# A change to a kernel

A Trainium2 kernel in Tile. Each change is traced through the code before it is run; then its result is given, and at the end why.

## The inputs

From the reference program:

~~~python
D_MODEL = 1024
BATCH = 1
SEQ = 512
DEPTH = 1
N_META = 16
ATTN_HEADS = 4
ATTN_HEAD_DIM = 64
ATTN_VALUE_DIM = 2 * ATTN_HEAD_DIM
ATTN_WIDTH = ATTN_HEADS * ATTN_VALUE_DIM
CONV_WIDTH = D_MODEL - ATTN_WIDTH
CONV_K = 3
MIX_WIDTH = ATTN_WIDTH + CONV_WIDTH
IN_PROJ_WIDTH = 3 * ATTN_WIDTH + 3 * CONV_WIDTH
N_EXPERTS = 16
EC_CAPACITY_FACTOR = 2
D_FF_EXPERT = 2 * D_MODEL
ROPE_THETA = 10000.0
Q_BLOCK = 128
NORM_EPS = 1e-6
DEPTH_2 = 2
CHUNK = 64
N_MEM = 256
N_A_LAYERS = DEPTH_2 // 2
N_B_LAYERS = DEPTH_2 - N_A_LAYERS
EPS = 1e-6
M_HEADS = 4
M_HEAD_DIM = D_MODEL // M_HEADS
M_WIDTH = M_HEADS * M_HEAD_DIM
CONV_W = 4
B_HEADS = 8
QK_NOPE = 128
QK_ROPE = 64
QK_HEAD = QK_NOPE + QK_ROPE
V_HEAD = 128
B_WIDTH = B_HEADS * V_HEAD
Q_LORA = 384
KV_LORA = 256
MEM_HEADS = 4
MEM_HEAD_DIM = 128
MEM_WIDTH = MEM_HEADS * MEM_HEAD_DIM
A_IN = 2 * M_WIDTH + 3 * M_WIDTH + 2 * M_HEADS + 2 * MEM_WIDTH
B_IN = Q_LORA + B_WIDTH + 2 * MEM_WIDTH
A_MIX = M_WIDTH + MEM_WIDTH
def setup_inputs(seed=0):
    out = dict(first_inputs(seed))
    for name, value in second_inputs(seed + 1).items():
        if name != "x":
            out[name + "_2"] = value
    return out
def setup_inputs(seed=0):
    import zlib
    import numpy as np
    out = dict(_drawn_inputs(seed))
    spreads = {}
    factors = {'lambda_q1': 8.0,
     'attn_subln_g': 4.578,
     'ffn_norm_g': 4.658,
     'a_norm_2': 6.581,
     'a_conv_b_2': 64.0,
     'a_ig_bias_2': 200.0,
     'a_h_norm_2': 8.0,
     'b_norm_2': 8.0,
     'b_q_lat_norm_2': 8.0,
     'b_q_gain_2': 8.0,
     'kv_norm_2': 8.0,
     'kv_lat_norm_2': 8.0,
     'k_gain_2': 8.0,
     'mem_norm_2': 8.0,
     'mem_q_gain_2': 8.0,
     'mem_k_gain_2': 8.0}
    for name, (base, spread) in spreads.items():
        noise = np.random.default_rng([zlib.crc32(name.encode()), seed]).standard_normal(out[name].shape)
        drawn = base * np.exp(spread * noise) if base else spread * noise
        out[name] = __import__('jax').numpy.asarray(drawn.astype(out[name].dtype))
    for name, factor in factors.items():
        out[name] = (out[name] * factor).astype(out[name].dtype)
    return out
~~~

## The kernel

This version passes the check below. Parts that the changes do not touch are left out, as marked.

~~~python
import math
from contextlib import ExitStack, nullcontext
import numpy as np
import concourse.bass as bass
import concourse.tile as tile
from concourse import mybir
F32 = mybir.dt.float32
F32R = mybir.dt.float32r
BF16 = mybir.dt.bfloat16
I32 = mybir.dt.int32
AF = mybir.ActivationFunctionType
OP = mybir.AluOpType
# ... lines 13 to 15 left out
L = 528
# ... lines 17 to 23 left out
def consts():
    p = np.arange(128)
    out = {}
    out["c_ident"] = np.eye(128, dtype=np.float32)
    inv = (10000.0 ** (-np.arange(0, 64, 2, dtype=np.float64) / 64)).astype(np.float32)
    ang = (np.arange(L, dtype=np.float32)[None, :] * inv[p % 32][:, None]).astype(np.float32)
    sgn = np.where((p // 32) % 2 == 0, -1.0, 1.0).astype(np.float32)[:, None]
    out["c_rope"] = np.stack([np.cos(ang), np.sin(ang) * sgn], 1).astype(np.float32)
    pos = np.zeros((128, 2, 5), np.float32)
    for t, (m, c0) in enumerate(XT):
        n = c0 + np.arange(m)
        pos[:m, 0, t], pos[:m, 1, t] = n // 16 * 16, n % 16
    slot = np.broadcast_to(np.arange(1, CAP + 1, dtype=np.float32), (128, CAP))
    sel = np.zeros((128, 4), np.float32)
    for h in range(4):
        sel[[h, 4 + h], h] = 1.0
    ntri = np.where(p[None, :] > p[:, None], -1e30, 0.0).astype(np.float32)
    low = np.where((p >= 4) & (p < 8), -1.0, 0.0).astype(np.float32)[:, None]
    out["c_mask"] = np.concatenate([sel, ntri, low], 1)
    bm = np.where((p[:, None] < 64) & (p[None, :] >= 64), -1e30, 0.0)
    out["c_bmisc"] = np.concatenate([np.broadcast_to(inv, (128, 32)), bm], 1).astype(np.float32)
    out["c_iota"] = np.arange(128, dtype=np.float32)[None, :]
    out["c_misc"] = np.concatenate([pos.reshape(128, 10), slot], 1).astype(np.float32)
    return out
class Kern:
    def __init__(self, ctx, tc, A, dbg):
        self.ctx, self.tc, self.A, self.dbg = ctx, tc, A, dbg
# ... lines 51 to 53 left out
        self.cst = ctx.enter_context(tc.tile_pool(name="cst", bufs=1))
        self.wp = ctx.enter_context(tc.tile_pool(name="wp", bufs=1))
# ... lines 56 to 64 left out
    def load_vecs(self, pool):
        nc, A = self.nc, self.A
        srcs = {"cw": A["conv_w"][0] if "conv_w" in A else None, "sg": A.get("attn_subln_g"),
# ... lines 68 to 70 left out
                "kg": A["k_gain_2"][None, 0:128], "qg": A["b_q_gain_2"][:, 0:128]}
# ... lines 72 to 83 left out
    def vecs(self, ps):
        pt = self.t(ps, [128, 512], F32, "T", 2)
        self.nc.tensor.transpose(pt[:, :128], self.vrows, self.ident)
# ... lines 87 to 94 left out
    def t(self, pool, shape, dt=F32, name=None, bufs=None):
        self.n += 1
        kw = {} if bufs is None else {"bufs": bufs}
        return pool.tile(shape, dt, name=name or f"t{self.n}", **kw)
# ... lines 99 to 104 left out
        src, shape, pool, bufs, gain = self.queue[i][:5]
# ... lines 106 to 182 left out
    def tp(self, out, src, ident):
        i = self.nc.tensor.transpose(out, src, ident)
# ... lines 185 to 190 left out
    def rsqrt(self, pool, v, name):
# ... lines 192 to 195 left out
        nc.vector.tensor_single_scalar(y.bitcast(I32), v.bitcast(I32), 1, op=OP.logical_shift_right)
        nc.vector.tensor_scalar(y.bitcast(I32), y.bitcast(I32), -1.0, float(0x5f3759df), op0=OP.mult, op1=OP.add)
        nc.vector.tensor_scalar_mul(v, v, -0.5)
        for _ in range(3):
            nc.vector.tensor_mul(t, y, y)
            nc.vector.tensor_mul(t, t, v)
            nc.vector.scalar_tensor_tensor(y, t, 1.5, y, op0=OP.add, op1=OP.mult)
        return y
    def rstd(self, pool, ms, n, name):
        p, k = ms.shape
        v = self.t(pool, [128, k], F32, name + "v", 2)[:p]
        self.nc.vector.tensor_scalar(v, ms, 1.0 / n, EPS, op0=OP.mult, op1=OP.add)
        return self.rsqrt(pool, v, name)
    def rsqrt_s(self, pool, v, name):
# ... lines 210 to 216 left out
        nc.vector.scalar_tensor_tensor(y, t, 1.5, y, op0=OP.add, op1=OP.mult)
        return y
    def rstd_a(self, pool, ms, n, name):
# ... lines 220 to 223 left out
        nc.vector.tensor_scalar(v, ms, 1.0 / n, EPS, op0=OP.mult, op1=OP.add)
# ... lines 225 to 227 left out
        nc.vector.scalar_tensor_tensor(y, t, 1.5, y, op0=OP.add, op1=OP.mult)
# ... lines 229 to 240 left out
def chain(*gs_):
    for g in gs_:
        yield from g
# ... lines 244 to 246 left out
def interleave(*gens):
    st = [[g, float(c), 0.0] for g, c in gens]
    while st:
        s = min(st, key=lambda e: e[2] / e[1])
        try:
            s[2] += next(s[0])
        except StopIteration:
            st.remove(s)
def run_gen(g):
    for _ in g:
        pass
def block1(K):
    nc, tc, A = K.nc, K.tc, K.A
    cst = K.cst
    nc.scalar.preload_act_table_set("natural_log_exp_and_others")
    ident = K.t(cst, [128, 128], F32, "ident")
    nc.scalar.dma_start(ident, A["c_ident"])
    K.ident = ident
    K.eps = K.t(cst, [128, 1], F32, "eps")
# ... lines 266 to 289 left out
    nc.sync.dma_start(g_bc, A["mix_norm_g"].to_broadcast([128, D]))
# ... lines 291 to 318 left out
    for t in (0, 1, 4, 2, 3):
# ... lines 320 to 326 left out
        for hf in range(2):
            pt = K.t(ps, [128, 4, 128], F32, "T", 2)
            for c in range(4):
                cc = 4 * hf + c
                nc.tensor.transpose(pt[:, c, :m], hn[:m, cc * 128:(cc + 1) * 128], ident[:m, :m])
# ... lines 332 to 351 left out
        for cs in HALF:
# ... lines 353 to 391 left out
    def gen_conv(pair):
# ... lines 393 to 399 left out
        for j in range(2):
# ... lines 401 to 407 left out
            nc.vector.scalar_tensor_tensor(cv, u[:, 1:L + 1], wj[:, 1:2], cv, op0=OP.mult, op1=OP.add)
            nc.vector.scalar_tensor_tensor(cv, u[:, 2:L + 2], wj[:, 2:3], cv, op0=OP.mult, op1=OP.add)
# ... lines 410 to 417 left out
    def gen_attn(h):
# ... lines 419 to 421 left out
        def trans(a, t):
            m, c0 = XT[t]
            pt = K.t(ps, [128, 4, 128], F32, "T", 2)
            for kt in range(4):
                nc.tensor.transpose(pt[:, kt, :m], a[:m, XT[kt][1]:XT[kt][1] + 128], ident[:m, :m])
            K.split(aT[0][:, :, c0:c0 + m], aT[1][:, :, c0:c0 + m], pt[:, :, :m])
            if t == 4:
                pt = K.t(ps, [128, 4, 128], F32, "T", 2)
                nc.tensor.transpose(pt[:16, 0, :16], a[:16, 0:16], ident[:16, :16])
                split_m(slice(0, 16), pt[:16, 0, :16])
        pend = None
        for t in (4, 0, 1, 2, 3):
# ... lines 434 to 437 left out
            for i in range(2):
                s = K.t(ps, [128, 2, 512], F32, "S", 2)
# ... lines 440 to 450 left out
            nc.vector.scalar_tensor_tensor(es[0][:m], es[1][:m], rs[:m, 1:2], es[0][:m], op0=OP.mult, op1=OP.add)
# ... lines 452 to 460 left out
        for t in range(4):
            nc.tensor.transpose(pt[:16, t], am[:, t], ident)
        split_m(slice(16, L), pt[:16].rearrange("p a b -> p (a b)"))
        yield 900
        o = K.t(ps, [128, 2, 512], F32, "S", 2)
        hs = slice(h * 128, h * 128 + 128)
        for hf, cs in enumerate(HALF):
# ... lines 468 to 477 left out
        for cs in HALF:
# ... lines 479 to 487 left out
        nc.vector.scalar_tensor_tensor(y, t, -3.0, y, op0=OP.add, op1=OP.mult)
        nc.vector.tensor_mul(mixed[:, h], mixed[:, h], y)
        yield 900
    run_gen(chain(gen_qk(0, "q"), gen_qk(0, "k")))
    lamv = K.t(p, [128, 4, 64], F32, "lamv")
    for i, n in enumerate(("lambda_q1", "lambda_q2", "lambda_k1", "lambda_k2")):
        nc.gpsimd.dma_start(lamv[:, i], A[n].to_broadcast([128, 64]))
# ... lines 495 to 501 left out
    lam_init = 0.8 - 0.6 * math.exp(0.0)
# ... lines 503 to 505 left out
    interleave((chain(*(gen_attn(h) for h in range(4))), 60000),
               (chain(gen_qk(1, "q"), gen_qk(1, "k"), gen_v(1), gen_conv(0), gen_conv(1)), 100000))
# ... lines 508 to 510 left out
    K.p_pa = pa_b1
    route(K, mixed, pa)
def route(K, mixed, pa):
    nc, tc, A, ident = K.nc, K.tc, K.A, K.ident
    K.p_pm = tc.tile_pool(name="pm", bufs=1, side="right", reuse_waits="tile")
    K.pm = K.p_pm.__enter__()
    K.p_x1 = tc.tile_pool(name="ex1", bufs=1, side="right", reuse_waits="tile")
    K.pools["ex1"] = K.p_x1.__enter__()
    K.n0 = len(K.queue)
# ... lines 520 to 526 left out
    K.hn_d = nc.dram_tensor("hn_d", [L, D], F32, kind="Internal").ap()
    K.acc_d = nc.dram_tensor("acc_d", [L, D], F32, kind="Internal").ap()
    K.xs = [K.t(K.pm, [128, D], F32, f"x{t}") for t in range(4)]
# ... lines 530 to 533 left out
    K.iota = K.t(K.pm, [CAP, 128], F32, "iota")
    nc.sync.dma_start(K.iota, A["c_iota"].to_broadcast([CAP, 128]))
    g_bc = K.t(p, [128, D], F32, "g_bc")
    nc.sync.dma_start(g_bc, A["ffn_norm_g"].to_broadcast([128, D]))
    wr = K.t(p, [128, 8, NE], F32, "wr")
    nc.sync.dma_start(wr, A["w_router"][0].rearrange("(c p) e -> p c e", p=128))
    nc.gpsimd.tensor_tensor(wr, wr, K.v("fg")[:, :, None].to_broadcast([128, 8, NE]), op=OP.mult)
# ... lines 541 to 546 left out
    nc.gpsimd.tensor_copy(identr, ident[:96, :96])
    for i in range(2):
        nc.gpsimd.tensor_copy(aux[:, :, :, i], misc[:, 5 * i:5 * i + 5][:, :, None].to_broadcast([128, 5, NE]))
# ... lines 550 to 581 left out
    def router(t):
        m, c0 = XT[t]
        hT = K.t(p, [128, 8, 128], F32, "hnT", 2)
        for hf in range(2):
            pt = K.t(ps, [128, 4, 128], F32, "T", 2)
            for c in range(4):
                cc = 4 * hf + c
                nc.tensor.transpose(pt[:, c, :m], h[t][:, cc * 128:(cc + 1) * 128], ident[:m, :m])
# ... lines 590 to 605 left out
        nc.tensor.transpose(lt[:m, :NE], ls[:, :m], ident[:16, :16])
# ... lines 607 to 613 left out
        at = K.t(ps, [128, 512], F32, "Ra")
        nc.tensor.transpose(at[:16, :m], ex[:m], ident[:m, :m])
# ... lines 616 to 620 left out
    K.mr_d = nc.dram_tensor("mr_d", [2, 128, 2, 512], F32, kind="Internal").ap()
    K.mk_d = nc.dram_tensor("mk_d", [2, 128, 4, 256], F32, kind="Internal").ap()
    K.mv_d = nc.dram_tensor("mv_d", [2, 128, 2, 512], F32, kind="Internal").ap()
# ... lines 624 to 633 left out
        K.hold = hi if n == 0 else None
        w = K.w_get()
        K.hold = None
        for tiles in ((4, 0, 1), (2, 3)):
# ... lines 638 to 655 left out
    K.p_pe = tc.tile_pool(name="ex", bufs=1, reuse_waits="tile")
# ... lines 657 to 659 left out
    one1 = K.t(pb, [16, 1], F32, "one")
    nc.gpsimd.memset(one1, 1.0)
    one = one1.to_broadcast([16, L])
# ... lines 663 to 674 left out
    gt, cs = K.t(pc, [16, L], F32, "gt"), K.t(pc, [16, L], F32, "cs")
    nc.vector.tensor_scalar(gt, cur, -1.0, None, op0=OP.is_equal)
    nc.vector.tensor_tensor_scan(cs, one, gt, 0.0, op0=OP.mult, op1=OP.add)
    nc.vector.tensor_mul(cs, cs, gt)
    st = K.t(ps, [128, 512], F32, "R")
    for t in range(5):
        m, c0 = XT[t]
        nc.tensor.transpose(st[:m, t * NE:(t + 1) * NE], cs[:, c0:c0 + m], ident[:16, :16])
# ... lines 683 to 686 left out
    for t in range(5):
        m, c0 = XT[t]
        oh = K.t(pc, [128, NE, CAP], BF16, f"oh{t}")
        K.hold = nc.vector.tensor_tensor(oh[:m], misc[:m, 10:10 + CAP][:, None, :].to_broadcast([m, NE, CAP]),
                                sl[:m, t][:, :, None].to_broadcast([m, NE, CAP]), op=OP.is_equal)
# ... lines 692 to 710 left out
    K.idx = K.t(K.pm, [CAP, NE], I32, "idx")
    K.gate = K.t(K.pm, [CAP, NE], F32, "gate")
# ... lines 713 to 716 left out
    K.fi = K.t(K.pm, [CAP, 4, NE], F32, "fi")
    K.first = gather(K, 0)
    K.n_first = (K.n0 + K.n1, K.n0 + K.n1 + 2)
    nc.vector.tensor_add(K.gate, xs[:, :, 3], xs[:, :, 4])
    nc.vector.tensor_add(K.gate, K.gate, xs[:, :, 2])
    for t in range(4):
        nc.vector.tensor_scalar(K.fi[:, t], xs[:, :, 0], -float(NM + 128 * t), None, op0=OP.add)
# ... lines 724 to 730 left out
        hold, K.hold = K.hold, None if j < 2 else K.hold
        w = K.w_get(1 if j < 3 else 0, K.ring)
        K.hold = hold
# ... lines 734 to 743 left out
def mem_load(K, gain, mt):
    K.nc.sync.dma_start(gain, K.A["mem_norm_2"][None, :].to_broadcast([128, D]))
    for t in range(2):
        K.nc.sync.dma_start(mt[t], K.A["mem_2"][0, 128 * t:128 * t + 128])
def mem_norm(K, p, gain, mt, ms, junk=None):
    junk = junk or K.t(p, [128, D], BF16, "junk")
    K.nc.scalar.activation(junk, mt, AF.Square, accum_out=ms)
    r = K.rstd(p, ms[:, :], D, "rs")
    K.nc.scalar.activation(mt, mt, AF.Copy, scale=r)
    K.nc.gpsimd.tensor_tensor(mt, mt, gain, op=OP.mult)
def mem_keys(K, p, l, mks):
    nc, A = K.nc, K.A
    gk = K.t(p, [128, 2, 128], F32, "mkg")
    nc.sync.dma_start(gk[:, 0], A["mem_k_gain_2"][l:l + 1].to_broadcast([128, 128]))
    nc.sync.dma_start(gk[:, 1], A["mem_q_gain_2"][l:l + 1].to_broadcast([128, 128]))
# ... lines 759 to 768 left out
    nc.gpsimd.tensor_tensor(mk, mk, r[:, :, None].to_broadcast([128, 8, 128]), op=OP.mult)
    nc.gpsimd.tensor_tensor(mk, mk, gk[:, 0:1].to_broadcast([128, 8, 128]), op=OP.mult)
    yield 0
def mem_keysT(K, p, ps, l, mk):
    nc = K.nc
    for t in range(2):
        mkT = K.t(p, [128, 4, 128], F32, "m_raw", 2)
        pt = K.t(ps, [128, 4, 128], F32, "T", 2)
        for i in range(4):
            nc.tensor.transpose(pt[:, i], mk[:, 4 * t + i], K.ident)
# ... lines 779 to 782 left out
    A = K.A
# ... lines 784 to 794 left out
    slots = [(K.wp, 2)] * 2 + [("ex1", K.r1)] * K.r1
    for i, (a, s) in enumerate(mem(0)):
        K.stream([(a, s, *slots[i % len(slots)], None, "pool")])
    slots = slots[4:] + slots[:4]
    slots += [("pa:" + t, 1) for t in ("h10", "h11", "h00", "h01", "mx1", "mx0")] + [("ex2", K.r2)] * K.r2
    K.ring = len(slots)
# ... lines 801 to 807 left out
    cur, level, at = slots, 0, 0
# ... lines 809 to 814 left out
        at = (at + 1) % len(cur)
def gather(K, e, xg=None):
    if e < K.ne:
        K.xg = K.t(K.pools["ex"], [CAP, D], F32, "xg") if xg is None else xg
        return K.nc.gpsimd.indirect_dma_start(out=K.xg, out_offset=None, in_=K.hn_d,
                                       in_offset=bass.IndirectOffsetOnAxis(ap=K.idx[:, e:e + 1], axis=0))
def experts(K):
    nc, tc, A, ident = K.nc, K.tc, K.A, K.ident
# ... lines 823 to 829 left out
    def rows_66(src, dst):
        T = K.t(ps, [128, 2, 512], F32, "T")
        for c in range(8):
            K.tp(T[:, c // 4, (c % 4) * CAP:(c % 4 + 1) * CAP],
                                src[:, c * 128:(c + 1) * 128], ident[:CAP, :CAP])
# ... lines 835 to 839 left out
    def gemm(o, x, kk, w, first, last):
        for c in range(2):
            k = kk + c
# ... lines 843 to 848 left out
    def sums(y, e, tags, after):
# ... lines 850 to 853 left out
        nc.vector.tensor_tensor(oh, K.iota[:, None, :].to_broadcast([CAP, 4, 128]),
                                K.fi[:, :, e:e + 1].to_broadcast([CAP, 4, 128]), op=OP.is_equal)
# ... lines 856 to 867 left out
    def scatter(y, e):
        ys = K.xs[e % 2][:CAP]
        nc.scalar.activation(ys.rearrange("p (a b) -> p a b", a=2), y[:CAP], AF.Copy, scale=K.gate[:, e:e + 1])
        nc.gpsimd.indirect_dma_start(out=K.acc_d, out_offset=bass.IndirectOffsetOnAxis(ap=K.idx[:, e:e + 1], axis=0),
                                     in_=ys, in_offset=None, compute_op=OP.add)
# ... lines 873 to 876 left out
    def mem_T(t):
        o = K.t(ps, [128, 2, 512], F32, "T")
        for c in range(8):
            K.tp(o[:, c // 4, c % 4 * 128:c % 4 * 128 + 128], K.mt[t][:, c * 128:c * 128 + 128], ident)
# ... lines 881 to 884 left out
    K.pin = True
    K.hold = gather_T(0)
# ... lines 887 to 933 left out
    K.pin = False
    if not K.fuse:
        run_gen(left)
# ... lines 937 to 940 left out
        K.hold = K.last_y
# ... lines 942 to 951 left out
        K.hold = None
# ... lines 953 to 969 left out
def rows_T(K, ps, dst, src, cols):
    nc = K.nc
    for hf in range(2):
        pt = K.t(ps, [128, 4, 128], F32, "T", 2)
        for c in range(4):
            nc.tensor.transpose(pt[:, c], src[:, (4 * hf + c) * 128:(4 * hf + c + 1) * 128], K.ident)
        K.split(dst[0][:, 4 * hf:4 * hf + 4, cols], dst[1][:, 4 * hf:4 * hf + 4, cols], pt)
def mem_q(K, p, ps, w, hT, dst):
    nc, ident = K.nc, K.ident
# ... lines 979 to 990 left out
    nc.vector.tensor_scalar(v, ms, 128 * EPS, None, op0=OP.add)
    r = K.rsqrt(p, v, "m_rs").rearrange("p (t j) -> p t j", j=2)
    nc.vector.tensor_mul(q, q, r[:, :, :, None].to_broadcast([128, 4, 2, 128]))
    yield 0
    for j in range(2):
        o = K.t(ps, [128, 4, 128], F32, "T", 2)
        for t in range(4):
            nc.tensor.transpose(o[:, t], q[:, t, j], ident)
# ... lines 999 to 1005 left out
def mem_fetch(K, p, l, h, bufs=1, raw=("m_raw", 1)):
    nc = K.nc
    kv = [K.t(p, [128, 2, 256], F32R, f"m_kv{i}", bufs) for i in range(2)]
    raw = K.t(p, [128, 2, 256], F32, *raw)
    nc.sync.dma_start(raw[:, 0], K.mk_d[l][:, h])
    nc.sync.dma_start(raw[:, 1].rearrange("p (c d) -> p c d", c=2), K.mv_d[l][:, :, 128 * h:128 * h + 128])
    K.split(kv[0], kv[1], raw)
    return kv
def mem_attn(K, p, ps, kv, qT, dst, tp="m_pT"):
    nc = K.nc
    mkh = [x[:, 0] for x in kv]
    mvh = [x[:, 1].rearrange("p (c d) -> p c d", c=2) for x in kv]
    pT = [K.t(p, [128, 2, 512], F32R, f"{tp}{i}") for i in range(2)]
    for g in range(2):
        s = K.t(ps, [128, 2, 256], F32, "S", 2)
# ... lines 1021 to 1029 left out
        for t in range(2):
            nc.scalar.activation(e[:, t], e[:, t], AF.Copy, scale=st[:, 2, t:t + 1])
            for c in range(2):
                nc.tensor.transpose(pt[:, c, t], e[:, t, 128 * c:128 * c + 128], K.ident)
# ... lines 1034 to 1040 left out
def silu2(K, p, dst, src):
    th = K.t(p, [128, 512], F32, "e", 3)
    K.nc.scalar.activation(th, src, AF.Tanh, scale=0.5)
    K.nc.vector.scalar_tensor_tensor(dst, th, 1.0, src, op0=OP.add, op1=OP.mult)
def softmax_T(K, p, ps, s, scale, nb):
# ... lines 1046 to 1048 left out
    if isinstance(scale, float):
# ... lines 1050 to 1058 left out
    for c in range(nb):
        nc.tensor.transpose(pt[:, c], e[:, 128 * c:128 * c + 128], K.ident)
# ... lines 1061 to 1073 left out
def out_proj(K, ps, mixed, his, rest, final):
    order = ORDER
    mh = [{}, {}]
    for c, hi in zip(order, his):
        mh[0][c], mh[1][c] = hi, rest(c)
# ... lines 1079 to 1118 left out
def a_pre(K):
    nc, A, ident = K.nc, K.A, K.ident
    K.p_pre = K.tc.tile_pool(name="apre", bufs=1, side="right", reuse_waits="tile")
    p = K.pools["apre"] = K.p_pre.__enter__()
    K.ms = []
    K.gbc = K.t(p, [128, 2, D], F32, "gbc")
    nc.gpsimd.dma_start(K.gbc[:, 0], A["final_norm_g"][None, :].to_broadcast([128, D]))
    nc.gpsimd.dma_start(K.gbc[:, 1], A["a_norm_2"].to_broadcast([128, D]))
    K.gb = K.t(p, [8, 2], F32, "gb")
# ... lines 1128 to 1134 left out
        K.mt = [K.t(p, [128, D], F32, f"mt{t}") for t in range(2)]
        K.gm = K.t(p, [128, D], F32, "gm")
        mem_load(K, K.gm, K.mt)
def a_pre2(K):
    nc, p, ident = K.nc, K.pools["apre"], K.ident
# ... lines 1140 to 1145 left out
    K.wifs = [K.t(p, [128, 8, 40], F32R, f"wif{i}") for i in range(2)]
    K.split(K.wifs[0], K.wifs[1], wif)
    K.cr = K.t(p, [128, 6, 128], F32R, "cr")
    nc.gpsimd.tensor_copy(K.cr[:, 0:4], cs2[:, 0:4, None].to_broadcast([128, 4, 128]))
    nc.gpsimd.tensor_copy(K.cr[:, 4], cs2[:, 4:132])
    nc.gpsimd.tensor_copy(K.cr[:, 5], ident)
# ... lines 1152 to 1162 left out
def block2_a(K):
    nc, tc, A, ident = K.nc, K.tc, K.A, K.ident
    K.x_d = nc.dram_tensor("x_d", [4, 128, D], F32, kind="Internal").ap()
# ... lines 1166 to 1178 left out
    pt_ = tc.tile_pool(name="at", bufs=1, reuse_waits="tile")
# ... lines 1180 to 1200 left out
    for t in range(4):
# ... lines 1202 to 1206 left out
        nc.vector.tensor_scalar(v[:, 0:1], ms[:, 0:1], 1.0 / D, EPS, op0=OP.mult, op1=OP.add)
        nc.vector.tensor_scalar(v[:, 1:2], ms[:, 1:2], 1.0 / D, None, op0=OP.mult)
        nc.vector.scalar_tensor_tensor(v[:, 1:2], v[:, 0:1], EPS, v[:, 1:2], op0=OP.mult, op1=OP.add)
# ... lines 1210 to 1216 left out
        if K.fuse and t in (1, 2):
# ... lines 1218 to 1238 left out
    nc.vector.tensor_scalar(ig, o[0:8], K.gb[:, 0:1], None, op0=OP.add)
    nc.vector.tensor_scalar(f, o[32:40], K.gb[:, 1:2], None, op0=OP.add)
# ... lines 1241 to 1246 left out
    nc.vector.tensor_tensor_scan(m, lf, ig, 0.0, op0=OP.add, op1=OP.max)
    nc.gpsimd.memset(t2, 1.0)
    for t in range(4):
        ts = slice(128 * t, 128 * t + 128)
        nc.vector.tensor_tensor_scan(b[:, ts], t2[:, ts], lf[:, ts], 0.0, op0=OP.mult, op1=OP.add)
# ... lines 1252 to 1255 left out
    for S in range(4):
        for T in range(S + 1, 4):
            e = b[:, 128 * T - 1:128 * T]
            if T == S + 1:
                nc.vector.tensor_copy(tot[:, S, T:T + 1], e)
            else:
                nc.vector.tensor_add(tot[:, S, T:T + 1], tot[:, S, T - 1:T], e)
    RR = [K.t(p, [128, D], F32, "hn", 2)[:8] for _ in range(2)]
    for S in range(4):
        r, of = RR[S // 2], offs[S] - offs[S // 2 * 2]
        nc.vector.tensor_copy(r[:, of:of + 128], bm[:, 128 * S:128 * S + 128])
        for T in range(S + 1, 4):
            at = of + 128 * (T - S)
            nc.vector.tensor_scalar(r[:, at:at + 128], bm[:, 128 * T:128 * T + 128], tot[:, S, T:T + 1], None, op0=OP.add)
    for r, (a_, b_) in zip(RR, ((0, 896), (896, 1280))):
        rt = R2[:8, a_:b_]
        nc.scalar.activation(rt, r[:, :b_ - a_], AF.Copy)
        nc.vector.scalar_tensor_tensor(rt, rt.bitcast(F32), K.src[1][:8, 132:133], r[:, :b_ - a_], op0=OP.mult, op1=OP.add)
    o = K.t(ps, [128, 512], F32, "T", 2)
    for t in range(4):
        ts = slice(128 * t, 128 * t + 128)
        nc.tensor.transpose(o[:, 8 * t:8 * t + 4], ig[:4, ts], ident[:4, :4])
        nc.tensor.transpose(o[:, 8 * t + 4:8 * t + 8], m[:4, ts], ident[:4, :4])
# ... lines 1279 to 1286 left out
    K.p_pq = tc.tile_pool(name="aq", bufs=1, side="right", reuse_waits="tile")
# ... lines 1288 to 1296 left out
    def gen_qk(h, which):
        w = K.w_get()
        d = [K.t(pq, [128, 2, 512], F32R, f"{'qk'[which]}{i}") for i in range(2)]
        for j in range(2):
# ... lines 1301 to 1308 left out
            for x_ in range(1, 4):
                nc.vector.scalar_tensor_tensor(cv, u[:, x_:x_ + 512], cw[:, x_:x_ + 1], cv, op0=OP.mult, op1=OP.add)
# ... lines 1311 to 1314 left out
    def gen_zo(h):
# ... lines 1316 to 1320 left out
        for j in range(2):
# ... lines 1322 to 1325 left out
            nc.vector.scalar_tensor_tensor(mx, th, 1.0, mx, op0=OP.add, op1=OP.mult)
            yield 5200
    def gen_attn(h):
        q, k, v = (qkv[x, h] for x in "qkv")
        pT = [K.t(p, [128, 1280], F32R, f"pT{i}") for i in range(2)]
        for S in range(4):
            n = 512 - 128 * S
            ss = slice(128 * S, 128 * S + 128)
            bc = K.t(ps, [128, 512], F32, "S", 2)
            K.mm(bc[:, :n], sel[:, h], R2[:, offs[S]:offs[S] + n], True, False)
            K.mm(bc[:, :128], cr[:, 4], cr[:, 5], False, True)
            wt = K.t(p, [128, 512], F32, "e", 3)
            nc.scalar.activation(wt[:, :n], bc[:, :n], AF.Exp, bias=cb[:, S, h:h + 1])
            s = K.t(ps, [128, 512], F32, "S", 2)
            K.acc(s[:, :n], [(k[a][:, j, ss], q[b_][:, j, 128 * S:]) for j in range(2) for a, b_ in TRIPLES])
            nc.vector.scalar_tensor_tensor(wt[:, :n], s[:, :n], 1.0 / 64, wt[:, :n], op0=OP.mult, op1=OP.mult)
            of = offs[S]
# ... lines 1343 to 1348 left out
        for T in range(4):
            o = K.t(ps, [128, 512], F32, "O", 1)
            K.acc(o[:, :258], [(pT[a][:, offs[S] + 128 * (T - S):offs[S] + 128 * (T - S) + 128], v[b_][:, S])
                               for S in range(T + 1) for a, b_ in TRIPLES])
# ... lines 1353 to 1366 left out
    def gen_gate(h):
        ht = hts[h]
        for j in range(2):
            pt = K.t(ps, [128, 4, 128], F32, "T", 2)
            for T in range(4):
                nc.tensor.transpose(pt[:, T], ht[:, T, 128 * j:128 * j + 128], ident)
# ... lines 1373 to 1387 left out
    def gen_mem(h):
        if h % 2 == 0:
            for x in (h, h + 1):
                mkv[x] = mem_fetch(K, p, 0, x, 2, ("m_raw", 2))
        yield from mem_attn(K, p, ps, mkv[h], mq[h], mixed[8 + h])
    gen_p = lambda h: chain(gen_v(h), gen_qk(h, 1), gen_qk(h, 0))
    run_gen(chain(gen_qk(0, 1), gen_qk(0, 0)))
    interleave((gen_attn(0), 13000), (gen_zo(0), 21000))
    mks = {}
    interleave((chain(gen_gate(0), mem_keys(K, p, 0, mks)), 1800), (gen_p(1), 31000))
    interleave((chain(mem_keysT(K, p, ps, 0, mks[0]), gen_attn(1)), 13000), (gen_zo(1), 21000))
    interleave((gen_gate(1), 900), (gen_memproj(0), 21000))
    interleave((chain(gen_mem(0), gen_mem(1)), 8000), (gen_p(2), 31000))
    interleave((gen_attn(2), 13000), (gen_zo(2), 21000))
    interleave((chain(gen_gate(2), mem_keys(K, p, 1, mks)), 1800), (gen_p(3), 31000))
    interleave((chain(mem_keysT(K, p, ps, 1, mks[1]), gen_attn(3)), 13000), (gen_memproj(1), 21000))
    interleave((chain(gen_mem(2), gen_gate(3), gen_mem(3)), 8800), (gen_zo(3), 24000))
# ... lines 1405 to 1411 left out
    K.px_ = tc.tile_pool(name="xres", bufs=1, reuse_waits="tile", side="right")
    K.x = x = K.t(K.px_.__enter__(), [128, 4, D], F32, "x")
    for t in range(4):
        nc.sync.dma_start(x[:, t], K.x_d[t])
    def rest(c):
# ... lines 1417 to 1423 left out
    out_proj(K, ps, lambda c: mixed[c], his, rest, final)
# ... lines 1425 to 1427 left out
def block2_b(K, out):
    nc, tc, A, ident = K.nc, K.tc, K.A, K.ident
# ... lines 1430 to 1433 left out
    wo = A["b_w_out_2"][0].rearrange("(c p) n -> p c n", p=128)
    po = ExitStack()
    pl = lambda name, **kw: po.enter_context(tc.tile_pool(name=name, bufs=1, reuse_waits="tile", **kw))
    ps = pl("bps", space=PSUM)
    pm = pl("bmix")
    mix8 = {c: K.t(pm, [128, 512], F32, f"mx{c}") for c in ORDER[:8]}
    vbuf = lambda: K.t(pm, [128, 4, 512], F32R, "v", 2)
    mix4 = []
    def mixed(c):
        if c in mix8:
            return mix8[c]
        if not mix4:
            mix4.append(vbuf())
        return mix4[0][:, c - 6 if c < 8 else c - 8].bitcast(F32)
    pb_ = ExitStack()
    pb = lambda name: pb_.enter_context(tc.tile_pool(name=name, bufs=1, reuse_waits="tile"))
    p0 = pb("b0")
    gw = [K.v("kvn"), K.v("bn")]
    wp = K.wp
    items = []
    for i in range(2):
        items.append((wa[:, 4 * i:4 * i + 4], (4, 320), wp, 2, gw[0][:, 4 * i:4 * i + 4]))
    for i in range(2):
        items.append((W[:, 4 * i:4 * i + 4, 0:384], (4, 384), wp, 2, gw[1][:, 4 * i:4 * i + 4]))
    col = lambda c0: items.append((W[:, :, c0:c0 + 256], (8, 256), wp, 2, gw[1]))
    keys = []
    def z(i, js):
        keys.append(("z", i, js))
        c0 = 384 + 128 * (2 * i + js[0])
        n = 128 * len(js)
        items.append((W[:, :, c0:c0 + n], (8, n), wp, 2, gw[1]))
    def mz(i, js):
        keys.append(("mz", i, js))
        c0 = 1920 + 128 * (2 * i + js[0])
        n = 128 * len(js)
        items.append((W[:, :, c0:c0 + n], (8, n), wp, 2, gw[1]))
    def mq_(i):
        keys.append(("mq", i))
        col(1408 + 256 * i)
    def q(i):
        keys.append(("q", i))
        items.append((wq[:, :, 384 * i:384 * i + 384], (3, 384), wp, 2, None))
    def kv(i):
        keys.append(("kv", i))
        items.append((wb[:, :, 512 * i:512 * i + 512], (2, 512), wp, 2, None))
# ... lines 1479 to 1489 stand in the diff
        return K.w_get()
    K.stream(items)
    out_items(K, wo)
    gpe = K.t(p0, [128, 1, 64], F32, "gpe")
    gcol = K.t(p0, [128, 1], F32, "gcol")
    nc.scalar.dma_start(gpe[:, 0], A["b_q_gain_2"][:, 128:192].to_broadcast([128, 64]))
    nc.vector.tensor_mul(gcol, K.v("kg"), K.v("qg"))
    maskr = K.t(p0, [128, 2, 128], F32R, "maskr")
    ckT = [K.t(p0, [128, 2, 512], F32R, f"ckT{i}") for i in range(2)]
    qlT = [K.t(p0, [128, 3, 512], F32R, f"qlT{i}") for i in range(2)]
    kpe = K.t(p0, [128, 4, 64], F32, "kpe")
    pss = K.t(p0, [128, 4], F32, "pss")
    trig = K.t(p0, [128, 2, 4, 32], F32, "trig")
    hT = [K.t(p0, [128, 8, 512], F32R, f"hT{i}") for i in range(2)]
    pn_ = tc.tile_pool(name="b1", bufs=1, reuse_waits="tile")
    p = pn_.__enter__()
    x = K.x
    gpk = K.t(p, [128, 1, 64], F32, "gpk")
    nc.scalar.dma_start(gpk[:, 0], A["k_gain_2"][None, 128:192].to_broadcast([128, 64]))
    for t in range(4):
        hn = K.t(p, [128, D], F32, "hn", 2)
        ms = K.t(p, [128, 1], F32, "ms", 2)
        nc.scalar.activation(hn, x[:, t], AF.Square, accum_out=ms)
        r = K.rstd(p, ms[:, :], D, "rs")
        nc.vector.tensor_scalar_mul(hn, x[:, t], r)
        rows_T(K, ps, hT, hn, slice(128 * t, 128 * t + 128))
    K.px_.__exit__(None, None, None)
    if hasattr(K, "p_pq"):
        K.p_pq.__exit__(None, None, None)
    cs = K.t(p, [128, 32 + 128], F32, "cs")
    nc.scalar.dma_start(cs, A["c_bmisc"])
    nc.gpsimd.tensor_copy(maskr[:, 0], cs[:, 32:160])
    nc.gpsimd.tensor_copy(maskr[:, 1], ident)
    pi_ = K.t(p, [128, 4], I32, "pos")
    nc.scalar.dma_start(pi_, A["positions_2"][0].rearrange("(t p) -> p t", p=128))
    pf = K.t(p, [128, 4], F32, "posf")
    nc.vector.tensor_copy(pf, pi_)
    ang, kk = K.t(p, [128, 4, 32], F32, "ang"), K.t(p, [128, 4, 32], F32, "kk")
    nc.vector.tensor_mul(ang, pf[:, :, None].to_broadcast([128, 4, 32]), cs[:, None, 0:32].to_broadcast([128, 4, 32]))
    nc.vector.tensor_scalar_mul(kk, ang, float(np.float32(1 / (2 * math.pi))))
    nc.vector.tensor_scalar_add(kk, kk, 12582912.0)
    nc.vector.tensor_scalar_add(kk, kk, -12582912.0)
    rest = 2 * math.pi
    for bits in (8, 11, None):
        c = rest
        if bits:
            e = math.floor(math.log2(rest)) + 1 - bits
            c = math.floor(rest / 2.0 ** e) * 2.0 ** e
        nc.vector.scalar_tensor_tensor(ang, kk, -c, ang, op0=OP.mult, op1=OP.add)
        rest -= c
    nc.vector.tensor_scalar(ang, ang, 3.1415925, -3.1415925, op0=OP.min, op1=OP.max)
    nc.scalar.activation(trig[:, 1], ang, AF.Sin)
    nc.vector.tensor_scalar_mul(kk, ang, -1.0)
    nc.vector.tensor_tensor(kk, kk, ang, op=OP.max)
    nc.vector.tensor_scalar(kk, kk, -1.0, math.pi / 2, op0=OP.mult, op1=OP.add)
    nc.scalar.activation(trig[:, 0], kk, AF.Sin)
    def rope_rows(pool, dst, src, heads):
        sh = [128, 4, heads, 32]
        cos = trig[:, 0][:, :, None, :].to_broadcast(sh)
        sin = trig[:, 1][:, :, None, :].to_broadcast(sh)
        x1, x2 = src[:, :, :, 0:32], src[:, :, :, 32:64]
        d1, d2 = dst[:, :, :, 0:32], dst[:, :, :, 32:64]
        for d, a, b, op in ((d1, cos, sin, OP.subtract), (d2, sin, cos, OP.add)):
            tb = K.t(pool, sh, F32, "rb1") if heads == 1 else \
                K.t(pool, [128, 512], F32, "e", 3)[:, :256].rearrange("p (t h d) -> p t h d", t=4, h=2)
            nc.gpsimd.tensor_tensor(d, x1, a, op=OP.mult)
            nc.vector.tensor_mul(tb, x2, b)
            nc.vector.tensor_tensor(d, d, tb, op=op)
    lg = K.t(p, [128, 256 + 384], F32, "lg")
    nc.scalar.dma_start(lg[:, 0:256], A["kv_lat_norm_2"][None, :].to_broadcast([128, 256]))
    nc.scalar.dma_start(lg[:, 256:640], A["b_q_lat_norm_2"].to_broadcast([128, 384]))
    def latent(width, n, g):
        acc = acc4(K, ps, width)
        run_gen(mm_part(K, acc, hT, 0, K.w_get(), 4, True, False))
        raw = K.t(p, [128, 4, width], F32, f"lat{n}")
        ms = K.t(p, [128, 4], F32, "lms", 2)
        sq = K.t(p, [128, 384], F32, "lsq")
        for t in mm_part(K, acc, hT, 4, K.w_get(), 4, False, True):
            nc.scalar.activation(sq[:, :n], acc[t][:, :n], AF.Square, accum_out=ms[:, t:t + 1])
            nc.vector.tensor_copy(raw[:, t], acc[t])
        r = K.rstd(p, ms[:, :], n, "lrs")
        for t in range(4):
            nc.vector.scalar_tensor_tensor(raw[:, t, :n], raw[:, t, :n], r[:, t:t + 1], g, op0=OP.mult, op1=OP.mult)
        return raw
    def latent_T(raw, n, dst):
        for c in range(n // 128):
            o = K.t(ps, [128, 4, 128], F32, "T", 2)
            for t in range(4):
                nc.tensor.transpose(o[:, t], raw[:, t, 128 * c:128 * c + 128], ident)
            K.split(dst[0][:, c], dst[1][:, c], o.rearrange("p t s -> p (t s)"))
    def gen_z(p, i, js, name="z", m0=0):
        w = get(name, i, js)
        for j in js:
            silu2(K, p, mixed(m0 + 2 * i + j), proj512(K, ps, w, hT, j - js[0]))
            yield 5200
    ckv = latent(320, 256, lg[:, 0:256])
    qlat = latent(384, 384, lg[:, 256:640])
    run_gen(gen_z(p, 0, (0, 1)))
    latent_T(ckv, 256, ckT)
    kr = ckv[:, :, 256:320]
    sq = K.t(p, [128, 4, 64], F32, "krs")
    nc.gpsimd.tensor_tensor(sq, kr, kr, op=OP.mult)
    nc.vector.reduce_sum(pss, sq, axis=AX.X)
    nc.gpsimd.tensor_tensor(kr, kr, gpk.to_broadcast([128, 4, 64]), op=OP.mult)
    rope_rows(p, kpe[:, :, None, :], kr[:, :, None, :], 1)
    latent_T(qlat, 384, qlT)
    pn_.__exit__(None, None, None)
    p = pb("b2")
    pq = pl("bq", side="right")
    qkv, mq = {}, {}
    def gen_q(pr):
        w = get("q", pr)
        qs = K.t(p, [128, 4, 2, 192], F32, "qs")
        ms = K.t(p, [128, 4, 2], F32, "msq")
        sq = K.t(p, [128, 256], BF16, "sq")
        for t in range(4):
            ts = slice(128 * t, 128 * t + 128)
            o = K.t(ps, [128, 512], F32, "P", 3)
            K.acc(o[:, :384], [(qlT[a][:, k, ts], w[b][:, k]) for k in range(3) for a, b in TRIPLES])
            nc.scalar.activation(qs[:, t], o[:, :384].rearrange("p (h d) -> p h d", h=2), AF.Copy)
            for hh in range(2):
                nc.scalar.activation(sq[:, :192], o[:, 192 * hh:192 * hh + 192], AF.Square, accum_out=ms[:, t, hh:hh + 1])
            yield 1500
        r = K.rstd(p, ms.rearrange("p t x -> p (t x)"), 192, "rsq").rearrange("p (t x) -> p t x", x=2)
        rq = K.t(p, [128, 4, 2], F32, "rq", 2)
        nc.vector.tensor_scalar_mul(rq, r, 192 ** -0.5)
        qg = qs[:, :, :, 128:192]
        nc.gpsimd.tensor_tensor(qg, qg, gpe[:, 0][:, None, None, :].to_broadcast([128, 4, 2, 64]), op=OP.mult)
        qp = K.t(p, [128, 4, 2, 64], F32, "qp")
        rope_rows(p, qp, qg, 2)
        qkv["q", pr] = qs, qp, rq
        yield 0
    def gen_kv(pr):
        w = get("kv", pr)
        ms = K.t(p, [128, 4, 2], F32, "msk")
        sq = K.t(p, [128, 256], BF16, "sq")
        ks = K.t(p, [128, 4, 2, 128], F32, "m_q")
        v = vbuf()
        v = [v[:, 2 * i:2 * i + 2].rearrange("p a (b h d) -> p (a b) h d", b=2, h=2) for i in range(2)]
        for t in range(4):
            ts = slice(128 * t, 128 * t + 128)
            o = K.t(ps, [128, 2, 2, 128], F32, "P", 3)
            K.acc(o, [(ckT[a][:, k, ts], w[b][:, k]) for k in range(2) for a, b in TRIPLES])
            for hh in range(2):
                nc.scalar.activation(sq[:, :128], o[:, hh, 0], AF.Square, accum_out=ms[:, t, hh:hh + 1])
            nc.vector.tensor_copy(ks[:, t], o[:, :, 0])
            K.split(v[0][:, t], v[1][:, t], o[:, :, 1])
            yield 1300
        nc.vector.tensor_add(ms, ms, pss[:, :, None].to_broadcast([128, 4, 2]))
        rk = K.rstd(p, ms.rearrange("p t x -> p (t x)"), 192, "rsk").rearrange("p (t x) -> p t x", x=2)
        kp = K.t(p, [128, 4, 2, 64], F32, "m_raw")
        nc.gpsimd.tensor_tensor(kp, kpe[:, :, None, :].to_broadcast([128, 4, 2, 64]),
                                rk[:, :, :, None].to_broadcast([128, 4, 2, 64]), op=OP.mult)
        nc.vector.tensor_mul(ks, ks, rk[:, :, :, None].to_broadcast([128, 4, 2, 128]))
        qkv["kv", pr] = ks, kp, v
        yield 0
    BASE = (0, 3, 5, 6)
    HALVES = [(slice(0, 64), slice(64, 128)), (slice(64, 128), slice(0, 64))]
    def gen_T(pr):
        qs, qp, rq = qkv["q", pr]
        ks, kp, v = qkv["kv", pr]
        def tr(src, name, gain):
            o = K.t(ps, [128, 4, 128], F32, "T", 2)
            for t in range(4):
                nc.tensor.transpose(o[:, t], src(t), ident)
            o = o.rearrange("p t s -> p (t s)")
            if name == "qpT":
                d = [K.t(pq, [128, 512], F32R, f"{name}{i}") for i in range(2)]
                for i, (r, x) in enumerate(HALVES):
                    nc.scalar.activation(d[i][r], o[r], AF.Copy)
                    nc.vector.tensor_sub(d[i][x], o[r], d[i][r].bitcast(F32))
                return d
            if name == "kpT":
                d = [[K.t(pq, [128, 512], F32R, f"{name}{i}{b}") for b in range(2)] for i in range(2)]
                for i, (r, x) in enumerate(HALVES):
                    for y in (r, x):
# ... lines 1666 to 1670 left out
            K.split(d[0], d[1], o, gain)
            return d
        qT = [tr(lambda t: qs[:, t, hh, 0:128], f"qT{hh}", None) for hh in range(2)]
        qpT = tr(lambda t: qp[:, t].rearrange("p h d -> p (h d)"), "qpT", None)
        kT = [tr(lambda t: ks[:, t, hh], f"kT{hh}", gcol) for hh in range(2)]
        kpT = tr(lambda t: kp[:, t].rearrange("p h d -> p (h d)"), "kpT", None)
        qkv[pr] = qT, kT, qpT, kpT, v, rq
        yield 900
    def gen_attn(pr):
        qT, kT, qpT, kpT, v, rq = qkv[pr]
        for hh in range(2):
            pT = [K.t(p, [128, 10, 128], F32R, f"pT{i}") for i in range(2)]
            for t in range(4):
                n = 128 * (t + 1)
                ts = slice(128 * t, n)
                s = K.t(ps, [128, 512], F32, "S", 2)
                terms = [(qT[hh][a][:, ts], kT[hh][b][:, :n]) for a, b in TRIPLES]
                terms += [(qpT[hh][:, ts], kpT[hh][b][:, :n]) for b in range(2)]
                for i, (l, r_) in enumerate(terms):
                    K.mm(s[:, :n], l, r_, i == 0, False)
                K.mm(s[:, ts], maskr[:, 1], maskr[:, 0], False, True)
                pt = softmax_T(K, p, ps, s[:, :n], rq[:, t, hh:hh + 1], t + 1)
                n = min(t + 1, 2)
                K.split(*(x[:, t:t + 3 * n - 2:3] for x in pT), pt[:, :n])
                if t > 1:
                    K.split(*(x[:, 5 + t:2 * t + 4] for x in pT), pt[:, 2:])
                yield 600 + 400 * t
            o = K.t(ps, [128, 512], F32, "O", 1)
            for c in range(4):
                for i, (a, b) in enumerate(TRIPLES):
                    K.mm(o[:, 128 * c:], v[a][:, c, hh], pT[b][:, BASE[c] + c:BASE[c] + 4],
                         c == 0 and i == 0, c == 3 and i == 2)
            mx = mixed(2 * pr + hh)
            nc.vector.scalar_tensor_tensor(mx, o, 0.5, mx, op0=OP.mult, op1=OP.mult)
            yield 1700
    def gen_mq(i):
        w = get("mq", i)
        def dst(j):
            mq[2 * i + j] = [K.t(p, [128, 4, 128], F32R, f"mqT{x}", 2) for x in range(2)]
            return mq[2 * i + j]
        yield from mem_q(K, p, ps, w, hT, dst)
    def gen_mem(h):
        kv = mem_fetch(K, p, 1, h, 1, ("e", 3))
        yield from mem_attn(K, p, ps, kv, mq[h], mixed(8 + h), tp="pT")
    A2, J0, J1 = (0, 1), (0,), (1,)
# ... lines 1716 to 1725 stand in the diff
        i = ORDER.index(c)
        if i == 0:
            return K.t(p, [128, 2, 512], F32R, "m_q")[:, 0]
        if i < 9:
            return K.t(pm, [128, 512], F32R, f"mx{ORDER[i - 1]}")
        return rests[:, i - 8]
    def acc2(n):
        nonlocal acc2t
        acc2t = o = [K.t(ps, [128, 2, 256], F32, *(("O", 1) if n % 2 and i else ("P", 3))) for i in range(2)]
        return [o[t // 2][:, t % 2] for t in range(4)]
    def part(t, cs, one=False):
        nonlocal prev
        for c in cs:
            for i, (a, b) in enumerate(TRIPLES):
                beg, end = c == 0 and i == 0, c == ORDER[-1] and i == 2
                with tc.issue_after(prev.ins) if (beg or end) and t % 2 and not one else nullcontext():
                    K.mm(acc[t], mh[a][c][:, 128 * t:128 * t + 128], wo_[c // 8][b][:, c % 8],
                         beg and (one or t % 2 == 0), end and (one or t % 2 == 1))
                if beg or end:
                    prev = K.last_mm
    def final(t, n, k):
        ns = slice(256 * n, 256 * n + 256)
        o = acc[t] if k == 1 else acc2t[t // 2]
        nc.vector.tensor_add(x[:, t:t + k, ns], x[:, t:t + k, ns], o if k == 2 else o[:, None])
        nc.sync.dma_start(out.rearrange("(t p) n -> p t n", p=128)[:, t:t + k, ns], x[:, t:t + k, ns])
    def gen_out():
        nonlocal x, wo_, acc
        hi = K.t(p0, [128, 8, 512], F32R, "hT0")
        x = K.t(p0, [128, 8, 512], F32, "hT1").rearrange("p (t a) b -> p t (a b)", t=4)
        for t in range(4):
            nc.sync.dma_start(x[:, t], K.x_d[t])
        wo_ = [K.w_get(0), K.w_get()]
        for i, c in enumerate(ORDER[:8]):
            mh[0][c], mh[1][c] = hi[:, i], rest(c)
            K.split(mh[0][c], mh[1][c], mixed(c))
        acc = acc2(0)
        for c in ORDER[:8]:
# ... lines 1763 to 1769 stand in the diff
        mh[0][c] = next(his)
        mh[1][c] = rest(c)
        K.split(mh[0][c], mh[1][c], mixed(c))
    for n in range(4):
        if n:
            wo_ = [K.w_get(0), K.w_get()]
            acc = acc2(n) if n < 3 else acc4(K, ps, 256)
        for cs in (ORDER[8:],) if n == 0 else (ORDER[:6], ORDER[6:8], ORDER[8:]) if n < 3 else (ORDER,):
            for t in range(4):
                part(t, cs, n == 3)
                if cs[-1] == ORDER[-1] and (n == 3 or t % 2):
                    final(t if n == 3 else t - 1, n, 1 if n == 3 else 2)
    pb_.close()
    po.close()
def emit(tc, A, dbg=None, stages=("b1",), ne=NE):
    with ExitStack() as ctx:
        if MANUAL:
            ctx.enter_context(tc.manual_schedule())
        K = Kern(ctx, tc, A, dbg or {})
        K.ne = ne
        K.r1, K.r2 = 7, 2
        K.n1 = 19
        K.fuse = "a" in stages and "ex" in stages
        if "b1" in stages:
            block1(K)
        if "ex" in stages:
            experts(K)
        elif "b1" in stages:
            K.p_pe.__exit__(None, None, None)
            K.p_pa.__exit__(None, None, None)
            K.p_x1.__exit__(None, None, None)
            K.p_pm.__exit__(None, None, None)
        if "test2" in stages:
            K.ident = K.t(K.cst, [128, 128], F32, "ident")
            tc.nc.scalar.dma_start(K.ident, A["c_ident"])
            with tc.tile_pool(name="vps", bufs=1, space=PSUM, reuse_waits="tile") as vps:
                with tc.tile_pool(name="vrp", bufs=1, reuse_waits="tile") as vrp:
                    K.load_vecs(vrp)
                    K.vecs(vps)
            K.mk_d, K.mv_d = A["mk"], A["mv"]
            if "a" in stages:
                K.p_pm = tc.tile_pool(name="pm", bufs=1, side="right", reuse_waits="tile")
                pm = K.p_pm.__enter__()
                K.xs = [K.t(pm, [128, D], F32, f"x{t}") for t in range(4)]
# ... lines 1814 to 1828 left out
_INS = ["x", "meta_tokens", "mix_norm_g", "w_in", "conv_w", "lambda_q1", "lambda_k1", "lambda_q2", "lambda_k2",
        "attn_subln_g", "w_out", "ffn_norm_g", "w_router", "w_gate", "w_up", "w_down", "final_norm_g", "mem_2",
        "positions_2", "a_norm_2", "a_w_in_2", "a_conv_w_2", "a_conv_b_2", "a_ig_bias_2", "a_fg_bias_2",
# ... lines 1832 to 1834 left out
def kernel(**inputs):
# ... lines 1836 to 1838 left out
    arrays = {n: np.ascontiguousarray(inputs[n]) for n in _INS}
    arrays.update({n: np.ascontiguousarray(a) for n, a in consts().items()})
    A = {}
    for n, a in arrays.items():
        A[n] = nc.dram_tensor(n, a.shape, mybir.dt.from_np(a.dtype), kind="ExternalInput").ap()
    A["out"] = nc.dram_tensor("out_0_dram", (512, D), F32, kind="ExternalOutput").ap()
    with tile.TileContext(nc, schedule_with_timeline_sim=True) as tc:
        emit(tc, A, stages=("b1", "ex", "a", "b"))
    r = _run(nc, [arrays], core_ids=[0])
    return np.asarray(r.results[0]["out_0_dram"]).reshape(1, 512, D)
~~~

## The check

Each version is built for the chip and then run in the instruction-level simulator with its race detector on. The run must end, and the outputs must be finite and agree with the reference within bounds. A version can fail by a data race, a semaphore race, a deadlock, NaN or inf, wrong values, a read of memory that it has not written, or a refusal by the build. The simulator fills memory that was never written with NaN and refuses most reads of bytes that still belong to an earlier tile. Tile gives a tile its slot at its first write; tiles of one tag take their slots in the order in which the code first writes them, while other ready work may be reordered; a deadlock over slots is found when the kernel is built. The race detector takes semaphore waits and drains, with what follows from them, as order. Queue order serves between TensorE's matmuls and transposes, except in the row-tile case below; on another engine it does not order a compute instruction's write after an earlier compute instruction's read, whatever the distance. It also counts as data races, when nothing orders them, two engines on one PSUM bank and 32-partition quadrant, reads included; two matmuls from different row tiles of one tiling mode into one bank and quadrant; and two Pool instructions in which different Q7 cores both read or both write the same 16 partitions, the cores being counted from each operand's start partition. A wait on an engine's compute instruction covers its earlier compute instructions. Most reads of SBUF or PSUM bytes last written under another tensor's name are refused, padding included.

## Change 1, to the kernel above

~~~diff
--- before.py
+++ after.py
@@ -1479,11 +1479,11 @@
     one = lambda f, i: f(i, (0, 1))
     h0 = lambda f, i: f(i, (0,))
     h1 = lambda f, i: f(i, (1,))
-    one(z, 0), q(0), kv(0)
+    one(z, 0), kv(0), q(0), one(z, 1)
     mq_(0), kv(1), q(1)
-    one(z, 1), kv(2), q(2), one(mz, 0)
-    one(z, 2), kv(3), q(3)
-    mq_(1), one(z, 3), one(mz, 1)
+    one(z, 2), kv(2), q(2), one(mz, 0)
+    one(z, 3), kv(3), q(3)
+    mq_(1), one(mz, 1)
     keys.reverse()
     def get(*key):
         assert keys.pop() == key, key
@@ -1716,10 +1716,10 @@
     Z = lambda i, js: gen_z(p, i, js)
     MZ = lambda i, js: gen_z(p, i, js, "mz", 8)
     S = lambda i: chain(gen_T(i), gen_attn(i))
-    run_gen(chain(gen_q(0), gen_kv(0)))
+    run_gen(chain(gen_kv(0), gen_q(0), Z(1, A2)))
     interleave((S(0), 8000), (chain(gen_mq(0), gen_kv(1), gen_q(1)), 22500))
-    interleave((chain(S(1), gen_mem(0)), 15000), (chain(Z(1, A2), gen_kv(2), gen_q(2), MZ(0, A2)), 32000))
-    interleave((chain(S(2), gen_mem(1)), 9000), (chain(Z(2, A2), gen_kv(3), gen_q(3)), 21600))
+    interleave((chain(S(1), gen_mem(0)), 15000), (chain(Z(2, A2), gen_kv(2), gen_q(2), MZ(0, A2)), 32000))
+    interleave((chain(S(2), gen_mem(1)), 9000), (chain(Z(3, A2), gen_kv(3), gen_q(3)), 21600))
     mh, x, wo_, acc, rests, acc2t = [{}, {}], None, None, None, None, None
     prev = None
     def rest(c):
@@ -1763,7 +1763,7 @@
             for t in range(4):
                 part(t, [c])
             yield 1300
-    interleave((chain(S(3), gen_mem(2), gen_mem(3)), 16000), (chain(gen_mq(1), Z(3, A2), MZ(1, A2), gen_out()), 42500))
+    interleave((chain(S(3), gen_mem(2), gen_mem(3)), 16000), (chain(gen_mq(1), MZ(1, A2), gen_out()), 32000))
     his = iter([K.t(pq, [128, 512], F32R, f"{x}{i}") for x in ("qT0", "kT0") for i in range(2)])
     rests = vbuf()
     for c in ORDER[8:]:
~~~

### Trace

**Step 1. The diff, hunk by hunk.**
- Hunk 1 reorders `items` and `keys`: z0, kv0, q0, z1, mq0, kv1, q1, z2, kv2, q2, mz0, z3, kv3, q3, mq1, mz1. It touches the weight stream in `wp` and the assertion in `get`.
- Hunk 2 makes the prologue kv0, q0, Z1. Z(2) goes beside S(1), and Z(3) goes beside S(2), ahead of `gen_kv(3)`. It touches tags "e", "P" and "v" and the `mixed` tiles.
- Hunk 3 removes Z(3) from the last interleave and lowers its weight to 32000.

**Step 2. Do keys and consumers agree?** `run_gen(gen_z(p, 0, (0, 1)))` takes z0. Then come `gen_kv(0), gen_q(0), Z(1, A2)`, which take kv0, q0, z1. The first interleave's second chain takes mq0, kv1, q1. The next takes z2, kv2, q2, mz0, then z3, kv3, q3, then mq1, mz1, and `gen_out` fetches output weights. Tuple elements are evaluated left to right, so `keys` has exactly this order. Each `get` is reached inside a single sequential chain, so interleaving cannot swap two. `assert keys.pop() == key` holds for all sixteen. Item shapes travel with their keys: kv (2, 512), q (3, 384), z (8, 256).

**Step 3. Does kv0 before q0 break a dependency?** `gen_kv(0)` reads `ckT`, `pss` and `kpe`, all written before `pn_` closes. `gen_q(0)` reads `qlT`, also written. Both make "sq" with one buffer in pool `p`, and each is finished before the next is written. `gen_T(0)` comes after both. This closes.

**Step 4. Which tile does each Z write?** `gen_z` calls `mixed(m0 + 2 * i + j)`. Z(1) gives c = 2, 3; Z(2) gives 4, 5; Z(3) gives 6, 7. `mixed` returns `mix8[c]` for c in `ORDER[:8]`, otherwise `mix4[0][:, c - 6 if c < 8 else c - 8]`. The value of `ORDER` is in a part left out. The index expression has a c < 8 branch with base 6, so 6 and 7 take indices 0 and 1, and 10 and 11 take 2 and 3. That gives four tiles in `mix4` and eight in `mix8`. It fits `gen_out`, which splits `ORDER[:8]` while S(3), the producer of 6 and 7, is still running. So Z(1), Z(2) and MZ(0) write `mix8` tiles, while Z(3) is the first caller that creates `mix4` by `mix4.append(vbuf())`.

**Step 5. What is the order of tag "v"?** `vbuf = lambda: K.t(pm, [128, 4, 512], F32R, "v", 2)` has two slots. Before the change the first writes were kv0, kv1, kv2, kv3, mix4, rests. kv3 then took kv1's slot, free after S(1), and mix4 took kv2's, free after S(2).
After the change they are:
- kv0: slot 0.
- kv1: slot 1.
- kv2: slot 0, once S(0) has read kv0.
- mix4: slot 1, once S(1) has read kv1. S(1) is wholly emitted in the preceding interleave.
- kv3: needs another slot. mix4 is held to the final split of `mixed(c)` for `ORDER[8:]`, so only kv2's slot can serve.
kv2 is last read in `gen_attn(2)` by `K.mm(o[:, 128 * c:], v[a][:, c, hh], ...)` with hh = 1. The question is whether kv3's first write can wait for that.

**Step 6. Where do the two stand in emission?** `interleave` advances the generator with the smallest cost over weight. The second chain has weight 21600: Z(3) is 2 × 5200 = 10400, `gen_kv(3)` is 4 × 1300 = 5200, and `gen_q(3)` is 4 × 1500 = 6000. The first chain has weight 9000: `gen_T` 900, then per hh 600 + 1000 + 1400 + 1800 + 1700 = 6500.
- The first segment of kv3, with `K.split(v[0][:, t], v[1][:, t], o[:, :, 1])`, is emitted when the second chain stands at 10400/21600 = 0.48. The first chain then stands near 4300 to 5700, within hh = 0.
- `gen_q(3)` ends at 21600/21600 = 1.0, with the first chain near 9000: 900 + 6500 + 600 + 1000, so hh = 1 has done t = 0 and 1. Its t = 2, t = 3 and the `o` matmuls are still to come.
The last reader of kv2 is therefore emitted well after kv3's first write.

**Step 7. Could reordering rescue it?** If engine queues keep code order, as `manual_schedule` suggests where `MANUAL` is set (its value is left out), the split for kv3 sits ahead of the later softmax work of S(2) on the same engine. ScalarE and VectorE are strict FIFO by the Trainium skill's PSUM page, section "Engine vs sequencer instructions". The split waits for the hh = 1 `o` matmuls. Those need `pT`, which is written by splits behind it. That is a closed cycle.
If ready work may pass, the tags still keep their order. kv3's P tiles (three slots, `"P", 3`) fill with t = 0, 1, 2, and their V halves cannot be split out. Then t = 3 and every P tile of `gen_q(3)` stand behind them, so `qs` is never complete. `rope_rows(p, qp, qg, 2)` writes tiles of "e", three slots, after `qs`. If the `e` of `softmax_T` has that tag (its allocation is left out), the "e" tiles of hh = 1, t = 2 and 3 come after them and are blocked too. The same cycle closes through "e".

**Step 8. Does the old code avoid it by something still present?** No: kv3 used kv1's slot, whose readers were all emitted before. Nothing frees mix4 early, since `mixed(6)` is read again by `scalar_tensor_tensor(mx, o, 0.5, mx, ...)` in `gen_attn(3)`, which itself needs kv3.

**Step 9. The remaining places.** Z(1) and Z(2) use "e" and a projection tile, with all their readers within `silu2`. The last interleave drops 10400 of cost and goes from 42500 to 32000, which only moves the pacing. `rests = vbuf()` comes after S(3), when kv3 is free. No pool grows: the same tiles are made in the same pools.

**Step 10. Forecast.** No wrong data or unordered access shows: Z values reach the same tiles, and keys match. The fault met first is the slot cycle on "v": kv3 waits for kv2's release, and the last reader of kv2 stands behind kv3's write. It does not depend on data and would be found while the kernel is built. The remaining doubt is the left-out scheduling flag and the left-out allocation in `softmax_T`. A deadlock is expected.

Verdict before the run: it deadlocks (chance of passing: 6 in 100).

### Result

The version deadlocked.

~~~text
DeadlockException: Deadlock detected!
Tile hT1_21239 (needed by I-21240, InstDMACopy from kernel.py::1756) is waiting for a slot of tag 'hT1' (without tag= or offset=, a tile's tag is its name) of pool 'b0' (bufs=1); all of that tag's slots are held by hT1_18035.
Tile hT0_21238 (needed by I-21261, InstActivation from kernel.py::174) is waiting for a slot of tag 'hT0' (without tag= or offset=, a tile's tag is its name) of pool 'b0' (bufs=1); all of that tag's slots are held by hT0_18034.
Tile raw_20394 (needed by I-20395, InstDMACopy from kernel.py::122) is waiting for a slot of tag 'raw' (without tag= or offset=, a tile's tag is its name) of pool 'wp' (bufs=2); all of that tag's slots are held by raw_20007, raw_20247.
Tile wh_20502 (needed by I-20504, InstActivation from kernel.py::177) is waiting for a slot of tag 'wh' (without tag= or offset=, a tile's tag is its name) of pool 'wp' (bufs=4); all of that tag's slots are held by wh_20249, wh_20396, wh_20400, wh_20492.
Tile v_20407 (needed by I-20418, InstActivation from kernel.py::174) is waiting for a slot of tag 'v' (without tag= or offset=, a tile's tag is its name) of pool 'bmix' (bufs=2); all of that tag's slots are held by v_19758, v_20253.
Tile P_20458 (needed by I-20459, InstMatmult from kernel.py::180) is waiting for a slot of tag 'P' (without tag= or offset=, a tile's tag is its name) of pool 'bps' (bufs=3); all of that tag's slots are held by P_20408, P_20420, P_20432.
If the tiles on a line above must be live at the same time, raise bufs= for their tag or give some of them another tag.
  line 1845, in kernel: with tile.TileContext(nc, schedule_with_timeline_sim=True) as tc:
~~~

## Trying a fix

Steps 5 to 7 found it: v_20407 is kv3's tile, barred by v_19758 (kv2) and v_20253 (mix4); the P, wp and hT lines follow. One cure here is to have `mix4` first written after kv3, with all of S(2) emitted. Running Z(3) between the last two interleaves supplies both.

~~~diff
--- before.py
+++ after.py
@@ -1483,5 +1483,5 @@
     mq_(0), kv(1), q(1)
     one(z, 2), kv(2), q(2), one(mz, 0)
-    one(z, 3), kv(3), q(3)
+    kv(3), q(3), one(z, 3)
     mq_(1), one(mz, 1)
     keys.reverse()
@@ -1720,5 +1720,6 @@
     interleave((S(0), 8000), (chain(gen_mq(0), gen_kv(1), gen_q(1)), 22500))
     interleave((chain(S(1), gen_mem(0)), 15000), (chain(Z(2, A2), gen_kv(2), gen_q(2), MZ(0, A2)), 32000))
-    interleave((chain(S(2), gen_mem(1)), 9000), (chain(Z(3, A2), gen_kv(3), gen_q(3)), 21600))
+    interleave((chain(S(2), gen_mem(1)), 9000), (chain(gen_kv(3), gen_q(3)), 11200))
+    run_gen(Z(3, A2))
     mh, x, wo_, acc, rests, acc2t = [{}, {}], None, None, None, None, None
     prev = None
~~~

kv3 again takes kv1's slot, whose readers end with S(1); `mix4` takes kv2's after S(2) is emitted, so neither waits on later code. Keys become kv3, q3, z3, mq1, mz1, as consumed. No tile or pool is added, and Z(1), Z(2) and the last interleave stay as changed. The remaining risks are the new pacing of `gen_out` beside S(3) and left-out allocations of tags such as "e" and "P"; both look smaller than the cured cycle. Chance of passing: 83 in 100.

The patched version passed the check.

The run confirms that the changed order builds and passes, though not on a chip. This cures the fault. Z(1), Z(2) and the shorter last interleave stay, but `run_gen(Z(3, A2))` gives up interleaving Z(3) with another chain. The weight 11200, which is 5200 + 6000, was not tested alone. Reading `v_19758` as kv2 and `v_20253` as `mix4` is likely from id order, not stated by the message.

## Why change 1 failed

A tag's tiles take slots in first-write order, and a held slot must be released by work that can still run; the rule comes from the message and the stated slot rule. Before the change kv3 was first written ahead of `mix4`: it took kv1's slot, whose readers were all written earlier, and `mix4` came only after S(2) had been emitted.

On a chip. The build stops while the instructions are being ordered, so no program exists and nothing reaches a chip.

The trace in hindsight. The forecast was right. Steps 5 and 6 decided it: the first-write order of `v`, and kv2's last reader behind kv3's write.

Recounting step 6: kv3 starts at 10400/21600 = 0.481. The first chain at 3900/9000 = 0.433 is behind, so it goes on to 5700, inside the stated "4300 to 5700". When the second chain reaches 21600 the first stands at 9000, as stated. But both ratios are then 1.0, and `min` takes the first entry, so hh = 1, t = 2 is emitted before the last segment of `gen_q(3)`, which costs 0 and holds `rope_rows`. Step 6 is therefore wrong that t = 2 is still to come when `gen_q(3)` ends, and step 7 is wrong that its `e` tiles come after those of `rope_rows`. The slip does not touch the cause: t = 3 and the `o` matmuls still come later, and all of hh = 1 is emitted after kv3's first split.

Step 7 foresaw three filled P tiles and a waiting fourth, and the message shows them. Its first branch leaned on the unprinted value of `MANUAL`. Its branch through "e" was a guess about left-out lines. The message lists no waiting e, S or pT tile, so it does not confirm that branch; it does not prove queue order either, since a tile that waits for its data rather than for a slot need not be listed. The failure settles that a cycle exists, though not the value of `MANUAL`. Step 4 inferred `ORDER` without seeing it. The patched version passed with kv3 ahead of `mix4`, which agrees with step 5.

To carry over. When a change moves work that lazily creates a long-lived tile in a shared tag, list the tag's first writes in the new order. For each one, check that the readers that release its slot can run before that write. Readers written before the new tile's first write are the plain case. A reader written after it closes a cycle when it stands behind the waiting write, through queue order, the order of a tag or data.
